# A change to a kernel

A Trainium2 kernel in raw Bass. Each change is traced through the code before it is run; then its result is given, and at the end why.

## The inputs

From the reference program:

~~~python
D_MODEL = 1024
BATCH = 1
SEQ = 512
DEPTH = 1
HEAD_DIM = 64
ROPE_DIM = HEAD_DIM // 4
ROPE_THETA = 500000.0
DIFF_HEADS = 4
DIFF_V_DIM = 2 * HEAD_DIM
NSA_HEADS = 8
NSA_KV_HEADS = 2
NSA_GROUP = NSA_HEADS // NSA_KV_HEADS
N_BRANCH = 3
CMP_BLOCK = 32
CMP_STRIDE = 16
CMP_HIDDEN = 4 * HEAD_DIM
SEL_BLOCK = 64
SEL_TOP_N = 16
WINDOW = 512
D_FF = 2816
Q_BLOCK = 128
SEL_Q_CHUNK = 64
MIX_WIDTH = DIFF_HEADS * DIFF_V_DIM + NSA_HEADS * HEAD_DIM
IN_SIZES = (DIFF_HEADS * 2 * HEAD_DIM, DIFF_HEADS * 2 * HEAD_DIM, DIFF_HEADS * DIFF_V_DIM,
            NSA_HEADS * HEAD_DIM) + (NSA_KV_HEADS * HEAD_DIM,) * 6 + (NSA_HEADS * N_BRANCH,)
IN_WIDTH = sum(IN_SIZES)
EPS = 1e-6
NEG_INF = -1e30
FORCE_SCORE = 1e9
DEPTH_2 = 2
N_MEM = 256
MIX_WIDTH_2 = D_MODEL
MEM_HEADS = 4
MEM_WIDTH = MEM_HEADS * HEAD_DIM
MAIN_WIDTH = MIX_WIDTH_2 - MEM_WIDTH
SB_HEADS = MAIN_WIDTH // HEAD_DIM
CONV_WIDTH = 3
D_FF_2 = -(-8 * D_MODEL // (3 * 256)) * 256
N_A_LAYERS = DEPTH_2 // 2
def setup_inputs(seed=0):
    out = dict(first_inputs(seed))
    for name, value in second_inputs(seed + 1).items():
        if name != "x":
            out[name + "_2"] = value
    return out
def setup_inputs(seed=0):
    import zlib
    import numpy as np
    out = dict(_drawn_inputs(seed))
    spreads = {}
    factors = {'lambda_k1': 8.0,
     'lambda_q2': 8.0,
     'cmp_pe_k': 8.0,
     'mix_norm_2': 3.147,
     'kv_norm_2': 37.273,
     'ffn_norm_2': 4.401,
     'mem_norm_2': 8.0,
     'final_norm_2': 8.23}
    for name, (base, spread) in spreads.items():
        noise = np.random.default_rng([zlib.crc32(name.encode()), seed]).standard_normal(out[name].shape)
        drawn = base * np.exp(spread * noise) if base else spread * noise
        out[name] = jnp.asarray(drawn.astype(out[name].dtype))
    for name, factor in factors.items():
        out[name] = (out[name] * factor).astype(out[name].dtype)
    return out
~~~

## The kernel

This version passes the check below. Parts that the changes do not touch are left out, as marked.

~~~python
from contextlib import ExitStack
import numpy as np
import concourse.bass as bass
from concourse import mybir
P = 128
S = 512
NT = S // P
D = 1024
KC = D // P
FF = 2816
FC = FF // P
M = 256
DH = 64
# ... lines 14 to 16 left out
NCMP = 31
# ... lines 18 to 20 left out
RING = 4
# ... lines 22 to 26 left out
U0 = {}
_u = 0
for _name, _n in PARTS:
    U0[_name] = _u
# ... lines 31 to 42 left out
K_ONE, K_NEG, K_TRI, K_ID, K_COS, K_SIN, K_ROW = 0, 128, 256, 384, 512, 1024, 1536
NCONST = K_ROW + 32
B_ID, B_CAUSAL, B_STRICT, B_CMP = 0, 128, 256, 384
# ... lines 46 to 49 left out
NIDX, SQ0, ADD0 = {}, {}, {}
_q = _a = 0
for _i, (_name, _n) in enumerate(NORMS):
    NIDX[_name], SQ0[_name], ADD0[_name] = _i, _q, _a
    _q += _n
    _a += max(_n - 1, 0)
PROJ = {
# ... lines 57 to 69 left out
    if part not in MEM_BESIDE or slot < 4:
# ... lines 71 to 78 left out
    return slots.index(slot) if slot in slots else None
OUT_ORDER = {"out1": tuple(range(KC)), "outA": (0, 1, 2, 3, 4, 6, 7, 5), "outB": (6, 7, 0, 1, 2, 3, 4, 5)}
# ... lines 81 to 83 left out
JOBS = {}
_t = _f = _tf = _rf = 0
for _part, _units in PROJ.items():
    JOBS[_part] = []
# ... lines 88 to 98 left out
        elif _kind in ROTARY:
# ... lines 100 to 107 left out
XN = {n: i for i, n in enumerate(
# ... lines 109 to 148 left out
    for part in ("mix1", "mixA", "mixB"):
# ... lines 150 to 162 left out
EVENTS = {part: attention_events(qs) for part, qs in ATT.items()}
QUADS = [x for part in ("mix1", "mixA", "mixB") for x in ATT[part]]
SUB_AT = 6
TILE_END = {t: n for n, t in enumerate(t for t, x in enumerate(ATT["mix1"]) if x["end"] and t >= 4)}
# ... lines 167 to 173 stand in the diff
LAG_T = 4
SB_AHEAD = 4
LAG_V = 6
SBANKS = 6
def program(nc, xT, memT, wstream, small, consts, constsb, out):
    F, R, BF = mybir.dt.float32, mybir.dt.float32r, mybir.dt.bfloat16
    ALU, ACT, AX = mybir.AluOpType, mybir.ActivationFunctionType, mybir.AxisListType
    ctx = ExitStack()
    with ctx:
        def sb(name, shape, dt=F):
            return ctx.enter_context(nc.sbuf_tensor(name, shape, dt))
        def sem(name):
            return ctx.enter_context(nc.semaphore(name))
        X = sb("X", [P, KC, S])
        XH = sb("XH", [P, KC, S], R)
        XL = sb("XL", [P, KC, S], R)
        W = sb("WORK", [P, FC, S])
        RAW = sb("RAW", [P, RING, D])
        WH = sb("WH", [P, RING, KC, P], R)
        WL = sb("WL", [P, RING, KC, P], R)
        HH = sb("HH", [P, 2, S], R)
        HL = sb("HL", [P, 2, S], R)
        RSTD = sb("RSTD", [P, S])
        LNV = sb("LNV", [P, S])
        SQ = sb("SQ", [P, 2, S])
        TMP = sb("TMP", [P, 2, S])
        Y0 = sb("Y0", [P, S])
# ... lines 201 to 203 left out
        PT = sb("PT", [P, 2, S])
        CST = sb("CST", [P, NCONST])
        CSB = sb("CSB", [P, NCONSTB], BF)
        SM = sb("SM", [P, NSMALL])
        MK = sb("MK", [P, 2, 2, M])
        MV = sb("MV", [P, 2, 2, M])
# ... lines 210 to 212 left out
        GATE = sb("GATE", [P, NT, 24])
        LAM = sb("LAM", [P, 8])
        HID = sb("HID", [P, 2, 2, 2 * NCMP])
# ... lines 216 to 218 left out
        RSTDM = sb("RSTDM", [P, M])
        LT = sb("LT", [P, 2, S])
        PS = ctx.enter_context(nc.psum_tensor("PS", [P, 8, S], F))
        Q = W
        V_DIFF = W[:, 14:18, :]
        V_SEL = W[:, 18, :].rearrange("p (t c) -> p t c", t=NT)
        V_WIN = W[:, 19, :].rearrange("p (t c) -> p t c", t=NT)
        V_SB = W[:, 14:20, :].rearrange("p a b -> p (a b)").rearrange("p (t c) -> p t c", t=NT)
        ASLOT = [PB[:, 2, :], PB[:, 3, :], W[:, 20, :], W[:, 21, :]]
        LSLOT = [PB[:, 0, :], PB[:, 1, :], LT[:, 0, :], LT[:, 1, :]]
        ESLOT = [PT[:, 0, :], PT[:, 1, :], TMP[:, 0, :], TMP[:, 1, :]]
        PSLOT = [PB[:, m, :] for m in range(4)] + [W[:, 20, :], W[:, 21, :], Y0[:, :], ACC[:, :]]
        Z = W[:, 16:20, :].rearrange("p a b -> p (a b)").rearrange("p (t c) -> p t c", t=2)[:, :, 0:S + 2]
        BH = HH[:, :, :].rearrange("p a b -> p (a b)")[:, 0:16 * 2 * NCMP].rearrange("p (l n) -> p l n", l=16)
        BL = HL[:, :, :].rearrange("p a b -> p (a b)")[:, 0:16 * 2 * NCMP].rearrange("p (l n) -> p l n", l=16)
        BT = PT[:, :, :].rearrange("p a b -> p (a b)")[:, 0:16 * 2 * NCMP]
        ONES, NEGS, TRI = CST[:, K_ONE:K_ONE + P], CST[:, K_NEG:K_NEG + P], CST[:, K_TRI:K_TRI + P]
        IDF = CST[:, K_ID:K_ID + P]
        COS, SIN = CST[:, K_COS:K_COS + S], CST[:, K_SIN:K_SIN + S]
        MEM_IN = W[:, 0:4, :].rearrange("p a b -> p (a b)")
# ... lines 239 to 245 stand in the diff
            if stage.startswith("mem"):
                c, r = 4 + k // 2, slice((k % 2) * M, (k % 2 + 1) * M)
                return XH[:, c, r], XL[:, c, r]
            return XH[:, k, 0:cols], XL[:, k, 0:cols]
        def gain(name, k):
            return SM[:, GCOL[name] + k:GCOL[name] + k + 1]
# ... lines 252 to 255 left out
        xd_ready, xp_ready = sem("xd_ready"), sem("xp_ready")
        y_copied = sem("y_copied")
# ... lines 258 to 263 left out
        unit_done = sem("unit_done")
        sq_ready = sem("sq_ready")
        sq_added = sem("sq_added")
        ssq_done = sem("ssq_done")
        ln_done = sem("ln_done")
        rstd_ready = sem("rstd_ready")
        sub_ready = sem("sub_ready")
        xh_ready = sem("xh_ready")
        xn_ready = sem("xn_ready")
# ... lines 273 to 275 left out
        gu_free = sem("gu_free")
        h_ready = sem("h_ready")
        hk_hi = sem("hk_hi")
        hk_ready = sem("hk_ready")
# ... lines 280 to 285 stand in the diff
        rotated = [sem(f"rotated{i}") for i in range(2)]
        turned = sem("turned")
        roped = sem("roped")
        qk_done = sem("qk_done")
# ... lines 290 to 312 left out
        def sb_cols(t, width):
            at = (t // 8 % 2) * (P, 2 * P, 0, 0)[t % 8 // 2]
            return slice(at, at + width)
        SBSTEPS = [(2 * c + r, j) for c in range(6) for j in range(NT - 1, -1, -1) for r in range(2)]
# ... lines 317 to 324 stand in the diff
            own = X_ON_DVE[part]
            a = sum(len(X_ON_DVE[p]) for p in POSTS[:POSTS.index(part)])
            if k in own:
                eng.wait_ge(xd_ready, a + own.index(k) + 1)
            else:
                eng.wait_ge(xp_ready, KC * POSTS.index(part) - a + k + 1 - sum(n < k for n in own))
        def mem_piece(k):
            return MEM_IN[:, k * M:(k + 1) * M]
# ... lines 333 to 363 left out
        def _(pool):
            def split_unit(v, i=None):
                s = v % RING
                pool.wait_ge(hi_done, v + 1 if i is None else i * RING + (v + 1))
                pool.tensor_tensor(WL[:, s, :, :].rearrange("p a b -> p (a b)"), RAW[:, s, :],
                                   WH[:, s, :, :].rearrange("p a b -> p (a b)").bitcast(F),
                                   ALU.subtract).then_inc(split_ready, 1)
            def split_units(a, b):
                v = a
                while v < b and v % RING:
                    split_unit(v)
                    v += 1
                turns = (b - v) // RING
                if turns:
                    with pool.Fori(0, turns) as i:
                        for s in range(RING):
# ... lines 380 to 395 stand in the diff
                    pool.wait_ge(sb_hi, t + 1)
# ... lines 397 to 414 stand in the diff
            split_units(U0["outB"] + RING, NLOAD)
        @block.scalar
        def _(act):
            def round_unit(v, i=None):
# ... lines 419 to 423 left out
                else:
                    act.wait_ge(loaded[(v // 2) % LOADS], n if i is None else i * 16 + n)
                act.activation(WH[:, v % RING, :, :].rearrange("p a b -> p (a b)"), RAW[:, v % RING, :],
                               ACT.Copy).then_inc(hi_done, 1)
            def unit(u, i=None):
                act.wait_ge(unit_done, u + 1 if i is None else i * RING + (u + 1))
            def tables():
                act.preload_act_table_set("natural_log_exp_and_others")
            def round_x(src, gain_name, ready, chunks=range(KC)):
                for k in chunks:
                    ready(k)
                    act.activation(split_x(gain_name, k)[0], src(k), ACT.Copy, scale=gain(gain_name, k)
                                   ).then_inc(xh_ready, 1)
            def squares(name, src, n, ready=None, after=None):
                for k in range(n):
                    if ready:
                        ready(k)
                    if k >= 2:
                        act.wait_ge(sq_added, ADD0[name] + max(k - 2, 1))
                    act.activation(SQ[:, k % 2, :], src(k), ACT.Square).then_inc(sq_ready, 1)
                    if after:
                        after(k)
            def rstd(name, n, bank, dst=None, cols=S):
                act.wait_ge(ssq_done, NIDX[name] + 1)
                ln = LNV[:, :] if dst is None else dst
                act.activation(ln, PS[:, bank, 0:cols], ACT.Ln, bias=EPSB[:, 0:1],
                               scale=1.0 / (n * P)).then_inc(ln_done, 1)
                act.wait_ge(ln_done, NIDX[name] + 1)
# ... lines 452 to 458 stand in the diff
                    act.dma_start(MEM_IN, memT).then_inc(mem_in, 16)
                elif 2 <= n < 6:
                    act.wait_ge(mem_in, 16 * (l + 1))
                    for k in (2 * n - 4, 2 * n - 3):
                        act.activation(split_x("mem", k)[0], mem_piece(k), ACT.Copy, scale=gain("mem", k)
                                       ).then_inc(xh_ready, 1)
                elif n == 6 and l == 0:
                    act.activation(MEM_SQ, MEM_IN, ACT.Square).then_inc(mem_sq, 1)
            def pre_norm(name, ready, before_last=None, chunks=range(KC), middle=None, late=None):
                def x(k):
                    return X[:, k, :]
                def wait(k):
                    if k == KC - 1 and before_last:
                        before_last()
                    ready(k)
                round_x(x, name, wait, chunks)
                if middle:
                    middle()
                squares(name, x, KC)
# ... lines 478 to 517 stand in the diff
                    if n < KC - 1:
                        act.wait_ge(xh_used, (KC - 1) * XH_USERS.index(part) + n + 1)
                    else:
                        refill(part, 1, KC - 1)
                    act.wait_ge(x_ready, KC * XU[stage] + k + 1)
                return ready
            def gate_up(l):
                u0 = U0[f"gu{l}"]
                def step(f, slot, i=None):
                    u = u0 + 2 * f
                    unit(u, i)
                    round_unit(u + RING, i)
                    n = FC * l + f + 1
                    act.wait_ge(g_scaled, n if i is None else i * 2 + n)
                    if f >= 2:
                        act.wait_ge(h_ready, n - 2 if i is None else i * 2 + (n - 2))
                    act.activation(SQ[:, slot, :], TMP[:, slot, :], ACT.Silu).then_inc(silu_done, 1)
# ... lines 535 to 541 left out
                for k in range(2):
                    act.wait_ge(h_ready, FC * l + k + 1)
                    act.activation(HH[:, k, :], W[:, k, :], ACT.Copy).then_inc(hk_hi, 1)
                step(FC - 2, 0)
                step(FC - 1, 1)
            def down(l):
# ... lines 548 to 566 left out
            def refill(part, n, off=0):
                for u in range(U0[part] + off, U0[part] + off + n):
                    unit(u)
                    round_unit(u + RING)
            def exps(y):
                for j in range(2 if y["kind"] == "diff" else 1):
                    s, n, q = y["s"] + j, y["n"], y["p"] // 4
                    act.wait_ge(nmax_ready, s + 1)
                    if j:
                        dst = TMP[:, y["m"] % 2, 0:n]
                        if y["p"] >= 2:
                            act.wait_ge(p_ready, y["p"] - 1)
                    else:
                        dst = PSLOT[4 * (q % 2) + y["m"]][:, 0:n]
# ... lines 581 to 629 left out
            def turn(x):
                act.wait_ge(flipped, x["c"])
                src = PS[:, flip_bank(x), :].rearrange("p (t c) -> p t c", t=NT)
                j = x["j"]
                func = ACT.Copy
                if x["kind"] == "mv":
                    dst, src = MV[:, j // 2, :, (j % 2) * P:(j % 2 + 1) * P], src[:, 0:2, :]
                elif x["kind"] == "dv":
                    dst = V_DIFF[:, :, j * P:(j + 1) * P]
                elif x["kind"] == "vs":
                    dst = V_SEL
                elif x["kind"] == "vw":
                    dst = V_WIN
                elif x["kind"] == "sv":
                    dst = V_SB[:, :, j * P:(j + 1) * P]
                else:
                    dst, src, func = GATE[:, :, :], src[:, :, 0:24], ACT.Sigmoid
                act.activation(dst, src, func).then_inc(turned, 1)
# ... lines 648 to 669 left out
            def project(part):
                jobs = JOBS[part]
# ... lines 672 to 708 left out
            def next_input(part, closed):
# ... lines 710 to 715 left out
                for k in chunks:
                    if k < KC - 1:
                        act.wait_ge(xh_used, (KC - 1) * XH_USERS.index(part) + k + 1)
                    if part == "projB":
                        act.activation(XH[:, k, :], X[:, k, :], ACT.Copy, scale=gain("kv", k)).then_inc(xh_ready, 1)
                    else:
# ... lines 722 to 725 left out
                        act.activation(XH[:, k, :], W[:, k, :], ACT.Copy).then_inc(xh_ready, 1)
# ... lines 727 to 732 left out
            round_x(lambda k: X[:, k, :], "ff1_pre", x_loaded, range(2))
            round_unit(1)
            pre_norm("ff1_pre", x_loaded, chunks=range(2, KC), middle=lambda: (round_unit(2), round_unit(3)))
            act.wait_ge(lam_sum, 1)
            act.activation(LAM[:, 2:4], PS[:, 6, 0:2], ACT.Exp).then_inc(lam_exp, 1)
            act.activation(SUMS[:, :, :].rearrange("p a b -> p (a b)"), CST[:, K_NEG:K_NEG + 2 * P],
                           ACT.Copy).then_inc(sums_ready, 1)
# ... lines 740 to 748 stand in the diff
            act.activation(KCT[:, 0:NCMP], PS[:, 6, 0:NCMP], ACT.Copy).then_inc(cmp_taken, 1)
            act.activation(VC[0:NCMP, :], PS[0:NCMP, 7, 0:P], ACT.Copy).then_inc(cmp_taken, 1)
            attention("mix1")
            split_tile(NT - 1)
            post_norm("mix_post", "out1")
            pre_norm("ff2_pre", x_normed("out1"))
# ... lines 755 to 763 stand in the diff
            pre_norm("ffnA", xh_left("outA", "mixA"))
            gate_up(2)
            down(2)
            tables()
            pre_norm("mixB", x_updated("ffnA"), lambda: refill("down2", 2, FC - 2))
# ... lines 769 to 782 left out
            round_o(OUT_ORDER["outB"], lambda k: act.wait_ge(sb_o, k + 1) if k < 6 else
# ... lines 784 to 793 left out
        def _(pe):
            def three(o, wh, wl, xh, xl, start, stop):
                pe.matmul(o, wh, xh, start=start, stop=False)
                pe.matmul(o, wh, xl, start=False, stop=False)
                return pe.matmul(o, wl, xh, start=False, stop=stop)
            def have(u, i=None):
                pe.wait_ge(split_ready, u + 1 if i is None else i * RING + (u + 1))
            def features(u, bank, stage, cols=S, first=False, i=None, release=False):
                have(u, i)
                for k in range(KC):
                    if first:
                        pe.wait_ge(xn_ready, KC * XN[stage] + k + 1)
                    mm = three(PS[:, bank, 0:cols], WH[:, u % RING, k, :], WL[:, u % RING, k, :],
                               *split_x(stage, k, cols), k == 0, k == KC - 1)
# ... lines 808 to 814 stand in the diff
                    if k == 0 or n == 0:
                        if (u, bank) == units[0] and not alone:
                            for v, _ in units:
                                have(v)
                        elif alone:
# ... lines 820 to 825 stand in the diff
                               *split_x(stage, k), k == 0, k == KC - 1)
# ... lines 827 to 852 stand in the diff
                    pe.wait_ge(sq_ready, SQ0[name] + 1)
                    src = SQ[:, 0, :]
                else:
                    pe.wait_ge(sq_added, ADD0[name] + KC - 1)
                    src = ACC[:, :]
                pe.matmul(PS[:, bank, :], ONES, src, start=True, stop=True).then_inc(ssq_done, 1)
            def gate_up(l, stage):
                u0 = U0[f"gu{l}"]
                n = SIDE[stage]
                side_by_side([(u0 + j, j) for j in range(n)], stage, 2 if stage == "ff1" else 0)
                for j in range(n, 4):
                    if j == SSQ_AT[stage]:
# ... lines 865 to 867 left out
                        if l == 0:
                            pe.wait_ge(lam_prod, 1)
                            pe.matmul(PS[:, 6, 0:2], ONES, LAM[:, 0:2], start=True, stop=True).then_inc(lam_sum, 1)
# ... lines 871 to 878 left out
            def down(l):
                u0 = U0[f"down{l}"]
                def step(k, order=range(KC), i=None):
# ... lines 882 to 884 left out
                    pe.wait_ge(hk_ready, n if i is None else i * RING + n)
                    for c in order:
                        if k == 0 and c == 0:
                            pe.wait_ge(gu_free, FC * (l + 1))
                        mm = three(PS[:, c, :], WH[:, u % RING, c, :], WL[:, u % RING, c, :],
                                   HH[:, k % 2, :], HL[:, k % 2, :], k == 0, False)
                    mm.then_inc(unit_done, 1)
                step(0, (4, 5, 6, 7, 0, 1, 2, 3))
                step(1)
                with pe.Fori(0, (FC - 2) // RING - 1) as i:
                    for s in range(RING):
                        step(2 + s, i=i)
                for k in range(FC - RING, FC - 2):
# ... lines 898 to 918 stand in the diff
            def flip(x):
                f = x["f"]
                pe.wait_ge(taken, x["t"] + 1)
                if x["kind"] == "sv" and x["j"] < 2:
# ... lines 923 to 926 left out
                for t in range(2 if x["kind"] == "mv" else NT):
                    mm = pe.transpose(PS[:, flip_bank(x), t * P:(t + 1) * P], turned_in[:, t * P:(t + 1) * P], IDF)
                mm.then_inc(flipped, 1)
            def compress(x):
                kv, t, u = int(x["kind"] == "w1v"), x["j"], x["u"]
                have(u)
                if t == 0:
# ... lines 934 to 936 left out
                    else:
                        pe.wait_ge(rstd_ready, NIDX["mix_pre"] + 1)
                for n in range(4):
# ... lines 940 to 945 left out
                    mm = pe.matmul(o, BH[:, l, :], wl, start=False, stop=l == 15)
                mm.then_inc(unit_done, 1)
            def hidden_turned(kv):
                pe.wait_ge(hid_raw, kv + 1)
                for hc in range(2):
                    mm = pe.transpose(PS[:, 7, hc * DH:hc * DH + 2 * NCMP],
# ... lines 952 to 965 left out
            def sb_tail(t):
# ... lines 967 to 970 left out
                for n in range(NT - j):
                    col, width, m = n * P, w - n * P, SUMS[:, 1 if n == 0 else 0, :]
                    for part in (XH, XL):
                        mm = pe.matmul(bank[:, col:w], m, part[:, (t - 2 * n) % 8, sb_cols(t - 2 * n, width)], start=False,
                                       stop=n == NT - j - 1 and part is XL, skip_group_check=True)
                mm.then_inc(sb_tri, 1)
# ... lines 977 to 991 left out
            def project(part, stage, norm=None):
                jobs = JOBS[part]
                side = SIDE.get(stage, 1)
                mem = JOBS[MEM_BY[part]] if part in MEM_BY else None
# ... lines 996 to 1005 stand in the diff
                    if side > 1 and i < side:
                        pass
                    elif "n" not in x:
                        compress(x)
                    else:
                        if x["free"] > 0:
                            pe.wait_ge(taken, x["free"])
                        if x["after"]:
# ... lines 1014 to 1016 left out
                        if part == "kv" and i == len(jobs) - 1:
                            pe.wait_ge(taken, jobs[i - 2]["t"] + 1)
# ... lines 1019 to 1029 left out
                    if k is not None:
                        if k == 0:
                            pe.wait_ge(taken, jobs[3]["t"] + 1)
# ... lines 1033 to 1049 left out
            def two_scores(part, ys):
# ... lines 1051 to 1055 left out
                for y in ys:
# ... lines 1057 to 1066 left out
                    mm = pe.matmul(PS[:, score_bank(y), 0:n], Q[r, c, i * P:(i + 1) * P], k, start=True,
# ... lines 1068 to 1072 left out
                for y in ys:
                    i = y["tile"]
                    if kind == "cmp":
                        mm = pe.matmul(PS[:, y["s"] % 4, 0:n], IDB, CSB[:, B_CMP + 32 * i:B_CMP + 32 * i + n],
                                       start=False, stop=True)
                    else:
                        mm = pe.matmul(PS[:, y["s"] % 4, n - P:n], IDB, CSB[:, B_CAUSAL:B_CAUSAL + P],
# ... lines 1080 to 1092 left out
            def transposes(x, b):
# ... lines 1094 to 1096 left out
                for y in x["members"]:
# ... lines 1098 to 1104 left out
                    mm = pe.transpose(PS[0:kp, 4 + e % 2, n * P:(n + 1) * P], src[:, b * P:b * P + kp], IDF)
                mm.then_inc(tr_done, 1)
            def values(part, x, b):
# ... lines 1108 to 1123 left out
                for g in range(2):
# ... lines 1125 to 1134 left out
                    mm = pe.matmul(o, v, PT[0:kp, e % 2, g * w:(g + 1) * w], start=start, stop=stop,
# ... lines 1136 to 1160 left out
            def output(part, stage):
                order = OUT_ORDER[part]
                for units in ((0, 1), (2,), (3,), (4,), (5,), (6,), (7,)):
                    for j in units:
                        have(U0[part] + j)
                    for n, k in enumerate(order):
# ... lines 1167 to 1169 left out
                        for j in units:
                            u = U0[part] + j
                            mm = three(PS[:, j, :], WH[:, u % RING, k, :], WL[:, u % RING, k, :],
# ... lines 1173 to 1188 left out
            for g in range(NG):
                n = slice(g * NCMP, (g + 1) * NCMP)
                for hc in range(2):
                    mm = pe.matmul(PS[0:NCMP, 7, g * DH:(g + 1) * DH], HID[:, 1, hc, n], w2[:, 1, hc, :],
# ... lines 1193 to 1230 left out
        def _(dve):
# ... lines 1232 to 1236 left out
            def low(stage, name, k, src):
                dve.wait_ge(xh_ready, KC * XN[stage] + k + 1)
                hi, lo = split_x(stage, k)
                dve.scalar_tensor_tensor(lo, src, gain(name, k), hi.bitcast(F),
                                         ALU.mult, ALU.subtract).then_inc(xn_ready, 1)
            def add_squares(name, chunks=range(1, KC)):
                for k in chunks:
                    dve.wait_ge(sq_ready, SQ0[name] + k + 1)
                    if k >= 2:
                        dve.wait_ge(sq_added, ADD0[name] + k - 1)
                    dve.tensor_tensor(ACC[:, :], SQ[:, 0, :] if k == 1 else ACC[:, :],
                                      SQ[:, k % 2, :], ALU.add).then_inc(sq_added, 1)
# ... lines 1249 to 1278 left out
            def down(l):
# ... lines 1280 to 1289 left out
                for k in range(2 + 2 * turns, FC - 1):
# ... lines 1291 to 1293 left out
                    if l < 2 and 16 <= k < 20:
                        for m in (2 * k - 32, 2 * k - 31):
                            low(f"mem{l}", "mem", m, mem_piece(m))
                if l == 0:
                    dve.wait_ge(mem_sq, 1)
# ... lines 1299 to 1305 stand in the diff
                dve.wait_ge(rstd_ready, NIDX[name] + 1)
                n = KC * POSTS.index(part)
                for k in range(KC + 2):
# ... lines 1309 to 1321 stand in the diff
                            dve.tensor_tensor(X[:, k, :], X[:, k, :], TMP[:, k % 2, :],
# ... lines 1323 to 1336 stand in the diff
                    if k < KC:
                        y_wait(dve, part, k)
                        dve.tensor_tensor(X[:, k, :], X[:, k, :], PS[:, k, :], ALU.add).then_inc(x_ready, 1)
                    if k >= 1 and stage:
                        low(stage, nxt, k - 1, X[:, k - 1, :])
                    elif k >= 2:
                        add_squares(nxt, chunks=(k - 1,))
                if stage:
                    add_squares(nxt)
            def rope(x):
                f = x["f"]
                dst = W[:, {"dq": 0, "nq": 4, "dk": 8, "ks": 12, "kw": 13}[x["kind"]] + x["j"], :]
                if x["c"] >= 2:
                    dve.wait_ge(roped, x["c"] - 1)
                dve.tensor_tensor(TMP[:, 0, :], SQ[:, f % 2, :], COS, ALU.mult).then_inc(dve_chain, 1)
# ... lines 1352 to 1354 left out
                dve.tensor_tensor(dst, TMP[:, 0, :], TMP[:, 1, :], ALU.add).then_inc(roped, 1)
# ... lines 1356 to 1369 left out
            def conv_take(x, bank):
                c, rs = x["j"], RSTD[:, :]
                dst = {"cg": W[:, 12 + c % 2, :], "cu": TMP[:, 0, :], "cb": TMP[:, 1, :]}[x["kind"]]
# ... lines 1373 to 1435 left out
            def project(part, norm):
                dve.wait_ge(rstd_ready, NIDX[norm] + 1)
                jobs = JOBS[part]
                rs = RSTD[:, :]
                for i, x in enumerate(jobs + [dict(kind="end")]):
                    kind, j = x["kind"], x.get("j")
                    last = i == len(jobs) - 1
# ... lines 1443 to 1447 left out
                    if "t" in x:
# ... lines 1449 to 1463 left out
                        else:
                            dst = {"kc": lambda: W[:, 20, :],
# ... lines 1466 to 1500 left out
            def scale(y):
# ... lines 1502 to 1514 left out
            def take(x):
# ... lines 1516 to 1518 left out
                if x["kind"] in ("diff", "mem"):
                    dst = W[:, y["chunk"], :]
                else:
                    dst = W[:, 4:8, y["tile"] * P:(y["tile"] + 1) * P]
# ... lines 1523 to 1556 left out
            def finish_heads(t):
# ... lines 1558 to 1561 left out
                if 0 <= h < 4:
                    dve.wait_ge(rstd_ready, NIDX[f"sub{h}"] + 1)
                    chain(dve.scalar_tensor_tensor(W[:, h, :], W[:, h, :], SM[:, C_SUB:C_SUB + 1], RSTD[:, :],
                                                   ALU.mult, ALU.mult))
                    dve.tensor_scalar(W[:, h, :], W[:, h, :], 1.0 - LAMBDA_INIT, None,
                                      ALU.mult).then_inc(sub_ready, 1)
# ... lines 1568 to 1572 left out
            dve.tensor_tensor(LAM[:, 0:2], SM[:, C_LAM:C_LAM + 2], SM[:, C_LAM + 2:C_LAM + 4],
                              ALU.mult).then_inc(lam_prod, 1)
            for name in ("ff1_post", "ff2_post"):
                g = SM[:, GCOL[name]:GCOL[name] + KC]
                chain(dve.tensor_scalar(g, g, 0.5, None, ALU.mult))
            for k in range(KC):
                low("ff1", "ff1_pre", k, X[:, k, :])
            add_squares("ff1_pre")
            dve.wait_ge(consts_in, 32)
            dve.tensor_copy(CSB[:, :], CSB_IN).then_inc(masks_ready, 1)
            dve.wait_ge(masks_ready, 1)
            dve.wait_ge(lam_exp, 1)
            chain(dve.tensor_tensor(LAM[:, 4:5], LAM[:, 3:4], LAM[:, 2:3], ALU.subtract))
# ... lines 1586 to 1592 stand in the diff
            chain(dve.tensor_tensor(g0, g0, CST[:, K_ROW:K_ROW + 32].rearrange("p (t h) -> p t h", t=NT),
                                    ALU.mult))
            attention("mix1")
            low_tile(NT - 1)
# ... lines 1597 to 1603 stand in the diff
            low_o("outA", (5,))
            add_y("outA", "ffnA", "ffnA")
            gate_up(2)
            down(2)
# ... lines 1608 to 1612 left out
            low_o("outB", OUT_ORDER["outB"])
# ... lines 1614 to 1617 left out
            dve.wait_ge(rstd_ready, NIDX["final"] + 1)
            for k in range(KC):
                dve.scalar_tensor_tensor(W[:, k, :], X[:, k, :], gain("final", k), RSTD[:, :],
                                         ALU.mult, ALU.mult).then_inc(out_ready, 1)
PRE = ["ff1_pre", "ff2_pre", "ffnA", "ffnB"]
POSTS = ["down0", "out1", "down1"]
POSTS_MEM = ["mem0", "mem1"]
MEM_BY = {"proj1": "mem0", "projA": "mem1"}
# ... lines 1626 to 1660 left out
def kernel(**inputs):
# ... lines 1662 to 1673 left out
    proj1 = np.stack([blocks[k][j] for k, j in PROJ["proj1"]])
# ... lines 1675 to 1722 left out
~~~

## The check

Each version is built for the chip and then run in the instruction-level simulator with its race detector on. The run must end, and the outputs must be finite and agree with the reference within bounds. A version can fail by a data race, a semaphore race, a deadlock, NaN or inf, wrong values, a read of memory that it has not written, or a refusal by the build. The simulator fills memory that was never written with NaN and refuses most reads of bytes that still belong to an earlier tile.

## Change 1, to the kernel above

~~~diff
--- before.py
+++ after.py
@@ -167,7 +167,9 @@
 LAG_C = 2
 HID_TURN = [("kw", 0), ("nq", 2)]
 POOL_X_AT = 2
-X_ON_DVE = {"down0": (0, 2, 4, 6), "out1": (0,), "down1": (0, 2, 4, 6)}
+X_ON_DVE = {"down0": tuple(range(KC)), "out1": (0,), "down1": tuple(range(KC))}
+Y_ORDER = {"down0": (5, 6, 7, 0, 1, 2, 3, 4), "down1": (5, 6, 7, 0, 1, 2, 3, 4)}
+XBANK = (0, 1, 2, 3, 4, 7, 5, 6)
 LASTX = (0, 0, KC - 1, KC - 1)
 SIDE = {"ff1": 2, "proj1": 2, "ff2": 2, "projA": 2, "ffnA": 2, "projB": 2, "kv": 2, "ffnB": 2}
 SSQ_AT = {"ff1": 3, "proj1": 3, "ff2": 3, "projA": 3, "ffnA": 3, "projB": 3, "ffnB": 3}
@@ -239,7 +241,7 @@
         MEM_SQ = W[:, 4:8, :].rearrange("p a b -> p (a b)")
         MEM_ACC = W[:, 8, 0:M]
         MEM_V = [W[:, 5, j * M:(j + 1) * M] for j in range(2)]
-        YC = {k: W[:, 11 + k, :] for k in (1, 2, 3)}
+        YC = {k: W[:, 7 + k, :] for k in (5, 6, 7)}
         CSB_IN = W[:, 8:10, :].rearrange("p a b -> p (a b)")[:, 0:NCONSTB]
         IDB = CSB[:, B_ID:B_ID + P]
         def split_x(stage, k, cols=S):
@@ -280,6 +282,7 @@
         last_hi, last_ready = sem("last_hi"), sem("last_ready")
         y_done = sem("y_done")
         y0_done = sem("y0_done")
+        xc_done = sem("xc_done")
         y_scaled = sem("y_scaled")
         taken = sem("taken")
         flipped = sem("flipped")
@@ -317,8 +320,10 @@
         def y_wait(eng, part, k):
             if part.startswith("out"):
                 eng.wait_ge(unit_done, U0[part] + k + 1)
-            elif k < KC - 1:
-                eng.wait_ge(y_done, (KC - 1) * int(part[-1]) + k + 1)
+                return
+            n = Y_ORDER[part].index(k) if part in Y_ORDER else k
+            if n < KC - 1:
+                eng.wait_ge(y_done, (KC - 1) * int(part[-1]) + n + 1)
             else:
                 eng.wait_ge(unit_done, U0[part] + FC)
         def x_wait(eng, part, k):
@@ -380,16 +385,13 @@
                             split_unit(v + s, i)
                 for v in range(v + turns * RING, b):
                     split_unit(v)
-            def update_x(part, units=()):
-                units = list(units)
+            def update_x(part):
                 for k in range(KC):
                     if k in X_ON_DVE[part]:
                         continue
                     pool.wait_ge(y_scaled, KC * POSTS.index(part) + k + 1)
                     pool.tensor_tensor(X[:, k, :], X[:, k, :], TMP[:, k % 2, :],
                                        ALU.add).then_inc(xp_ready, 1)
-                    if units:
-                        split_unit(units.pop(0))
             def low_softplus(a, b):
                 for t, (h, j) in list(enumerate(SBSTEPS))[a:b]:
                     w = S - j * P
@@ -397,18 +399,9 @@
                     pool.tensor_tensor(XL[:, t % 8, sb_cols(t, w)], LSLOT[t % 4][:, 0:w],
                                        XH[:, t % 8, sb_cols(t, w)].bitcast(F),
                                        ALU.subtract).then_inc(sb_lo, 1)
-            first = 0
-            for part, mem in (("down0", "mem0"), ("out1", None), ("down1", "mem1")):
-                if mem:
-                    u = U0[mem] + RING
-                    split_units(first, u)
-                    update_x(part, (u, u + 1))
-                    first = u + 2
-                else:
-                    split_units(first, U0["gu1"] + POOL_X_AT)
-                    update_x(part)
-                    first = U0["gu1"] + POOL_X_AT
-            split_units(first, U0["outB"] + 2)
+            split_units(0, U0["gu1"] + POOL_X_AT)
+            update_x("out1")
+            split_units(U0["gu1"] + POOL_X_AT, U0["outB"] + 2)
             low_softplus(0, 8)
             split_units(U0["outB"] + 2, U0["outB"] + RING)
             low_softplus(8, len(SBSTEPS))
@@ -452,7 +445,7 @@
                 act.activation(RSTD[:, :] if dst is None else dst, ln, ACT.Exp,
                                scale=-0.5).then_inc(rstd_ready, 1)
             def rstd_mem():
-                rstd("mem", KC, 0, RSTDM[:, :], M)
+                rstd("mem", KC, 6, RSTDM[:, :], M)
             def mem_split(l, n):
                 if n == 0:
                     act.wait_ge(hk_ready, (FC - 1) * l + 8)
@@ -478,40 +471,55 @@
                 if late:
                     late()
                 rstd(name, KC, 7)
+            def pre_norm_mem(name, part, mem):
+                n = KC * POSTS_MEM.index(mem)
+                def copy_back(k):
+                    act.wait_ge(xn_ready, KC * XN["proj1" if mem == "mem0" else "projA"] + k + 1)
+                    act.activation(X[:, k, :], PS[:, XBANK[k], :], ACT.Copy).then_inc(xc_done, 1)
+                for k in range(KC):
+                    if k == 0:
+                        refill(mem, 1, 0)
+                    if k == 2:
+                        refill(mem, 1, 1)
+                    if k == 4:
+                        unit(U0[mem] + 3)
+                    x_wait(act, part, k)
+                    act.activation(XH[:, k, :], PS[:, XBANK[k], :], ACT.Copy, scale=gain(name, k)
+                                   ).then_inc(xh_ready, 1)
+                    if k:
+                        copy_back(k - 1)
+                copy_back(KC - 1)
+                refill(mem, 2, 2)
+                squares(name, lambda k: X[:, k, :], KC, lambda k: act.wait_ge(xc_done, n + k + 1))
+                for y in JOBS[mem][2:]:
+                    turn(y)
+                rstd(name, KC, 7)
             def post_norm(name, part):
                 def ready(k):
-                    if part.startswith("out"):
-                        refill(part, 1, k)
+                    refill(part, 1, k)
                     if k == 0:
-                        act.wait_ge(y0_done, POSTS.index(part) + 1)
-                    elif part.startswith("down"):
-                        y_wait(act, part, k)
-                def after(k):
-                    if part.startswith("down") and k in YC:
-                        act.activation(YC[k], PS[:, k, :], ACT.Copy).then_inc(y_copied, 1)
-                squares(name, lambda k: PS[:, k, :] if k else Y0[:, :], KC, ready, after=after)
+                        act.wait_ge(y0_done, 1)
+                squares(name, lambda k: PS[:, k, :] if k else Y0[:, :], KC, ready)
+                rstd(name, KC, 0)
+            def post_norm_mem(name, part):
+                order = Y_ORDER[part]
+                def after(n):
+                    if order[n] in YC:
+                        act.activation(YC[order[n]], PS[:, order[n], :], ACT.Copy).then_inc(y_copied, 1)
+                squares(name, lambda n: PS[:, order[n], :], KC, lambda n: y_wait(act, part, order[n]), after)
                 if part == "down0":
                     rstd_mem()
-                if part.startswith("down"):
-                    refill(part, 1, FC - 2)
-                rstd(name, KC, 0)
-                if part.startswith("down"):
-                    refill(part, 1, FC - 1)
+                refill(part, 1, FC - 2)
+                rstd(name, KC, 7)
+                refill(part, 1, FC - 1)
             def round_o(chunks, ready):
                 for k in chunks:
                     ready(k)
                     act.activation(XH[:, k, :], W[:, k, :], ACT.Copy).then_inc(xh_ready, 1)
             def x_updated(stage):
                 return lambda k: act.wait_ge(x_ready, KC * XU[stage] + k + 1)
-            def x_normed(part, mem=None):
-                def ready(k):
-                    if mem and k == 2:
-                        refill(mem, 1, 0)
-                    if mem and k == 4:
-                        refill(mem, 1, 1)
-                        unit(U0[mem] + 3)
-                    x_wait(act, part, k)
-                return ready
+            def x_normed(part):
+                return lambda k: x_wait(act, part, k)
             def xh_left(part, stage):
                 def ready(k):
                     n = OUT_ORDER[part].index(k)
@@ -740,9 +748,8 @@
             gate_up(0)
             down(0)
             tables()
-            post_norm("ff1_post", "down0")
-            pre_norm("mix_pre", x_normed("down0", "mem0"), middle=lambda: refill("mem0", 2, 2),
-                     late=lambda: [turn(y) for y in JOBS["mem0"][2:]])
+            post_norm_mem("ff1_post", "down0")
+            pre_norm_mem("mix_pre", "down0", "mem0")
             project("proj1")
             tables()
             act.wait_ge(cmp_done, 1)
@@ -755,9 +762,8 @@
             gate_up(1)
             down(1)
             tables()
-            post_norm("ff2_post", "down1")
-            pre_norm("mixA", x_normed("down1", "mem1"), middle=lambda: refill("mem1", 2, 2),
-                     late=lambda: [turn(y) for y in JOBS["mem1"][2:]])
+            post_norm_mem("ff2_post", "down1")
+            pre_norm_mem("mixA", "down1", "mem1")
             project("projA")
             round_o((5,), lambda k: act.wait_ge(conv_done, k + 1))
             refill("outA", KC - 1)
@@ -808,7 +814,7 @@
                     if release and k < KC - 1:
                         mm.then_inc(xh_used, 1)
                 mm.then_inc(unit_done, 1)
-            def side_by_side(units, stage, alone=0, join=0):
+            def side_by_side(units, stage, alone=0, join=0, copied=None):
                 steps = [(k, units[0]) for k in range(alone)] + [(k, x) for x in units[1:] for k in range(alone)]
                 steps += [(k, x) for k in range(alone, KC) for x in units]
                 for n, (k, (u, bank)) in enumerate(steps):
@@ -820,6 +826,8 @@
                             have(u)
                     if k == 0 and join and (u, bank) == units[1]:
                         pe.wait_ge(taken, join)
+                    if k == 0 and copied is not None:
+                        pe.wait_ge(xc_done, copied + bank + 1)
                     if (u, bank) == units[0]:
                         pe.wait_ge(xn_ready, KC * XN[stage] + k + 1)
                     mm = three(PS[:, bank, :], WH[:, u % RING, k, :], WL[:, u % RING, k, :],
@@ -827,26 +835,26 @@
                     if k == KC - 1:
                         mm.then_inc(unit_done, 1)
             def mem_units(part, norm):
+                copied = 3 * POSTS_MEM.index(part)
                 if part == "mem0":
-                    pe.wait_ge(y0_done, 1)
+                    pe.wait_ge(y_copied, 2)
                     pe.wait_ge(mem_sum, 1)
-                    pe.matmul(PS[:, 0, 0:M], ONES, MEM_ACC, start=True, stop=True).then_inc(ssq_done, 1)
+                    pe.matmul(PS[:, 6, 0:M], ONES, MEM_ACC, start=True, stop=True).then_inc(ssq_done, 1)
                 for j, x in enumerate(JOBS[part]):
                     u = x["u"]
                     have(u)
                     if j == 0:
                         pe.wait_ge(xn_ready, KC * XN[part] + KC)
-                    if j < 3:
-                        pe.wait_ge(y_copied, 3 * POSTS_MEM.index(part) + j + 1)
-                    else:
-                        pe.wait_ge(taken, JOBS[part][0]["t"] + 1)
+                    if j % 2 == 0:
+                        pe.wait_ge(y_copied, copied + j // 2 + 1)
+                    if j == 2 and part == "mem0":
+                        pe.wait_ge(ln_done, NIDX["mem"] + 1)
                     for k in range(KC):
-                        mm = three(PS[:, 1 + j % 3, 0:M], WH[:, u % RING, k, :],
+                        mm = three(PS[:, 5 + j // 2, (j % 2) * M:(j % 2 + 1) * M], WH[:, u % RING, k, :],
                                    WL[:, u % RING, k, :], *split_x(part, k), k == 0, k == KC - 1)
                         if j == 0 and k == 3:
-                            if part == "mem0":
-                                pe.wait_ge(ln_done, NIDX["mem"] + 1)
-                            ssq(norm, 0)
+                            pe.wait_ge(y_copied, copied + 3)
+                            ssq(norm, 7)
                     mm.then_inc(unit_done, 1)
             def ssq(name, bank):
                 if name.startswith("sub"):
@@ -898,21 +906,23 @@
                     step(k)
                 for k in (FC - 2, FC - 1):
                     have(u0 + k)
+                order = Y_ORDER.get(f"down{l}", range(KC))
                 for c in range(KC + LAG_C):
-                    for k, bank in ((FC - 2, c), (FC - 1, c - LAG_C)):
-                        if not 0 <= bank < KC:
+                    for k, n in ((FC - 2, c), (FC - 1, c - LAG_C)):
+                        if not 0 <= n < KC:
                             continue
+                        bank = order[n]
                         if k == FC - 1:
-                            if bank == 0:
+                            if n == 0:
                                 pe.wait_ge(last_ready, l + 1)
                             hi, lo = XH[:, LASTX[l], :], XL[:, LASTX[l], :]
                         else:
-                            if bank == 0:
+                            if n == 0:
                                 pe.wait_ge(hk_ready, (FC - 1) * (l + 1))
                             hi, lo = HH[:, k % 2, :], HL[:, k % 2, :]
                         mm = three(PS[:, bank, :], WH[:, (u0 + k) % RING, bank, :],
                                    WL[:, (u0 + k) % RING, bank, :], hi, lo, False, k == FC - 1)
-                        if bank == KC - 1:
+                        if n == KC - 1:
                             mm.then_inc(unit_done, 1)
                         elif k == FC - 1:
                             mm.then_inc(y_done, 1)
@@ -996,10 +1006,12 @@
                 if side > 1:
                     if jobs[0]["free"] > 0:
                         pe.wait_ge(taken, jobs[0]["free"])
-                    join = mem[3]["t"] + 1 if mem else max(jobs[1]["free"], 0)
+                    join = 0 if mem else max(jobs[1]["free"], 0)
+                    copied = KC * POSTS_MEM.index(MEM_BY[part]) if mem else None
                     side_by_side([(x["u"], x["bank"]) for x in jobs[:side]], stage,
-                                 3 if mem else 2 if join else 0, join)
+                                 3 if mem else 2 if join else 0, join, copied)
                 if mem:
+                    pe.wait_ge(xc_done, copied + KC)
                     for y in mem[2:]:
                         flip(y)
                 for i, x in enumerate(jobs):
@@ -1299,7 +1311,7 @@
                     chain(dve.tensor_tensor(MEM_SQ[:, 0:4 * M], MEM_SQ[:, 0:4 * M], MEM_SQ[:, 4 * M:8 * M], ALU.add))
                     chain(dve.tensor_tensor(MEM_SQ[:, 0:2 * M], MEM_SQ[:, 0:2 * M], MEM_SQ[:, 2 * M:4 * M], ALU.add))
                     dve.tensor_tensor(MEM_ACC, MEM_SQ[:, 0:M], MEM_SQ[:, M:2 * M], ALU.add).then_inc(mem_sum, 1)
-            def post(name, part, stage, nxt, mem=None):
+            def post(name, part, stage, nxt):
                 y_wait(dve, part, 0)
                 dve.tensor_copy(Y0[:, :], PS[:, 0, :]).then_inc(y0_done, 1)
                 add_squares(name)
@@ -1309,13 +1321,7 @@
                     if k < KC:
                         if k >= 2:
                             x_wait(dve, part, k - 2)
-                        y = PS[:, k, :]
-                        if k == 0:
-                            y = Y0[:, :]
-                        elif mem and k in YC:
-                            dve.wait_ge(y_copied, 3 * POSTS_MEM.index(mem) + k)
-                            y = YC[k]
-                        dve.scalar_tensor_tensor(TMP[:, k % 2, :], y, gain(name, k),
+                        dve.scalar_tensor_tensor(TMP[:, k % 2, :], PS[:, k, :] if k else Y0[:, :], gain(name, k),
                                                  RSTD[:, :], ALU.mult, ALU.mult).then_inc(y_scaled, 1)
                         if k in X_ON_DVE[part]:
                             dve.wait_ge(y_scaled, n + k + 1)
@@ -1323,14 +1329,32 @@
                                               ALU.add).then_inc(xd_ready, 1)
                     if k >= 2:
                         low(stage, nxt, k - 2, X[:, k - 2, :])
-                    if mem and 1 <= k <= 4:
-                        take_mem(JOBS[mem][k - 1], k - 1)
                 add_squares(nxt)
-            def take_mem(x, j):
+            def post_mem(name, part, stage, nxt, mem):
+                add_squares(name)
+                dve.wait_ge(rstd_ready, NIDX[name] + 1)
+                n = KC * POSTS.index(part)
+                for k in range(KC + 1):
+                    if k < KC:
+                        y, bank = PS[:, k, :], PS[:, XBANK[k], :]
+                        if k in YC:
+                            dve.wait_ge(y_copied, 3 * POSTS_MEM.index(mem) + k - 4)
+                            y = YC[k]
+                        dve.scalar_tensor_tensor(bank, y, gain(name, k), RSTD[:, :],
+                                                 ALU.mult, ALU.mult).then_inc(y_scaled, 1)
+                        dve.wait_ge(y_scaled, n + k + 1)
+                        dve.tensor_tensor(bank, X[:, k, :], bank, ALU.add).then_inc(xd_ready, 1)
+                    if k >= 1:
+                        low(stage, nxt, k - 1, PS[:, XBANK[k - 1], :])
+                    if k in (2, 4):
+                        for j in (k - 2, k - 1):
+                            take_mem(JOBS[mem][j], j, JOBS[mem][k - 1])
+                add_squares(nxt)
+            def take_mem(x, j, last):
                 dve.wait_ge(rstd_ready, NIDX["mem"] + 1)
-                dve.wait_ge(unit_done, x["u"] + 1)
+                dve.wait_ge(unit_done, last["u"] + 1)
                 dst = MK[:, x["j"] // 2, x["j"] % 2, :] if x["kind"] == "mk" else MEM_V[x["j"] % 2]
-                dve.tensor_tensor(dst, RSTDM[:, :], PS[:, 1 + j % 3, 0:M],
+                dve.tensor_tensor(dst, RSTDM[:, :], PS[:, 5 + j // 2, (j % 2) * M:(j % 2 + 1) * M],
                                   ALU.mult).then_inc(taken, 1)
             def add_y(part, stage, nxt):
                 for k in range(KC + 1):
@@ -1586,7 +1610,7 @@
             chain(dve.tensor_scalar(LAM[:, 6:7], LAM[:, 4:5], LAMBDA_INIT, None, ALU.subtract))
             gate_up(0)
             down(0)
-            post("ff1_post", "down0", "proj1", "mix_pre", "mem0")
+            post_mem("ff1_post", "down0", "proj1", "mix_pre", "mem0")
             project("proj1", "mix_pre")
             dve.wait_ge(turned, FLIPS[JOBS["proj1"][8]["f"]]["c"])
             g0 = GATE[:, :, :].rearrange("p t (h b) -> p t h b", b=3)[:, :, :, 0]
@@ -1597,7 +1621,7 @@
             post("mix_post", "out1", "ff2", "ff2_pre")
             gate_up(1)
             down(1)
-            post("ff2_post", "down1", "projA", "mixA", "mem1")
+            post_mem("ff2_post", "down1", "projA", "mixA", "mem1")
             for s in range(2):
                 chain(dve.memset(Z[:, s, 0:2], 0.0))
             project("projA", "mixA")
~~~

### Trace

1. Hunks in order.
 - `X_ON_DVE` now holds all 8 chunks for down0/down1. `Y_ORDER` and `XBANK` are new.
 - `YC` becomes chunks 5, 6, 7 at W[12..14].
 - Semaphore `xc_done` is added.
 - `y_wait` maps through `Y_ORDER`.
 - Pool: `update_x` runs only for out1, and the splits become one long run.
 - `rstd_mem` reads bank 6.
 - ACT: `pre_norm_mem` and `post_norm_mem` are new, and `post_norm` is reduced to out1.
 - PE: `side_by_side` gets `copied`; `mem_units` moves to banks 5, 6, 7; the tail of `down` follows `Y_ORDER`; flips wait on `xc_done`.
 - DVE: `post_mem` works in PSUM, and `take_mem` takes pairs.

2. Tail of `down`. Order is 5,6,7,0,1,2,3,4. At c=0, FC-2 goes to bank 5. At c=2, FC-1 goes to bank 5 and gives y_done 1. At c=9, FC-1 goes to bank 4 (n=7) and gives unit_done. FC-2 gives unit_done at n=7, c=7. `y_wait` for chunk 5 has n=0 and waits y_done 7l+1; chunk 4 has n=7 and waits unit_done U0+22. Down2 keeps the natural order on both sides, with base 14. The counts agree.

3. `post_norm_mem`. ACT squares bank 5 and copies it to W[12] (y_copied 1), then bank 6 (2) and bank 7 (3), then squares banks 0..4. W[12..14] are the same three rows the old YC used, and hidden chunks 12..14 were consumed long before the tail. DVE `add_squares` only touches SQ and ACC.

4. PE `mem_units`, mem0. Is bank 6 free for the memory norm sum? `pe.wait_ge(y_copied, 2)` follows ACT's square and copy of bank 6. Job 0 writes bank 5 after y_copied 1. At k=3, `ssq(norm, 7)` waits y_copied 3 and the seventh sq_added, so bank 7 has been read. Job 1 uses the other half of bank 5. Its `start=True` clears bits over the whole bank, but job 0 is complete and the Trainium skill (PSUM page) says that data is left alone. Job 2 writes bank 6 after y_copied 2 and after `ln_done` for "mem", which is ACT's read of that bank. For mem1, copied=3, giving waits 4, 5 and 6, which match the second round of copies.

5. Is there a cycle between the norms and the weights? ACT waits for the mem ssq, which PE issues first; it needs y_copied 2 and mem_sum. mem_sum comes from DVE at the end of `down`, before `add_squares`. ACT then refills FC-2, giving mem unit 2. It waits for the post ssq, issued inside mem unit 0, whose weights were rounded during `down`. It then refills FC-1, giving mem unit 3. Pool does nothing but split here, so units 2 and 3 arrive. No cycle.

6. DVE `post_mem`, first trip. It waits rstd_ready, so ACT has read all banks and the ln of bank 7. k=0: PS[0] is scaled in place, y_scaled is waited on, X[0] is added, xd_ready 1. The wait covers the same-engine read-after-write. k=1: bank 1, then `low` of bank 0, which waits xh_ready. ACT raised that after `x_wait` on xd_ready, so the in-place add is complete.

7. Middle trips. k=2: takes of jobs 0 and 1 wait for job 1's unit, so PE has left bank 5. k=4: takes of jobs 2 and 3 wait for unit 3, so PE has left bank 6. k=5: y=W[12], output bank 7, whose ln was read before rstd_ready. k=6: y=W[13], output bank 5. k=7: y=W[14], output bank 6. Does anything still read banks 5 or 6? Only the takes did, earlier on DVE's own queue, and the later waits on y_scaled separate them. The old Y of 5, 6, 7 lives in YC; `y_copied` thresholds are k-4 = 1, 2, 3.

8. ACT beside DVE on one bank? ACT reads bank XBANK[k] for XH after xd_ready k+1; DVE meanwhile may scale chunk k+1 in another bank. DVE `low` of k reads it after xh_ready. `copy_back(k)` waits xn_ready for k, so it follows `low`. The three readings are serial, and no two engines share a bank. `copy_back` writes X[k] after DVE read X[k] for the add. `squares` waits xc_done n+k+1, which covers ACT's own write.

9. Can ACT and DVE block each other? At k, ACT needs xd k+1, then for `copy_back(k-1)` needs `low(k-1)`, which DVE issues in trip k after add k. That `low` needs xh k, already issued. At k=4, ACT waits for mem unit 3, which needs only PE and Pool. DVE trip 4 issues add 4 and `low(3)` before its takes. At k=2, `refill(mem,1,1)` waits for mem unit 1. All are satisfied by PE work that precedes `side_by_side`. XH 4..7 hold the memory split; the wait on unit 3 before XH[4] protects them.

10. PE `side_by_side`. alone=3, so each unit's weights are awaited at that unit's own k=0 step. Those are proj units 0 and 1, rounded at k=0 and k=2. It waits `copied + bank + 1`, where copied is 0 or 8. For banks 0 to 4 this is exactly the copy-back of the chunk in that bank. For bank 5 it would be one too low (chunk 6 needs 7). The job banks are in left-out lines. The old code protected the first two units only by the `join` on units[1] against mem banks 1..3, which fits low banks. Flips and later jobs follow `xc_done` copied+8, so every bank is drained there.

11. Counters. xd_ready: down0 gives 8, out1 gives 1, down1 starts at 9; `x_wait` computes a=0, 8, 9. Pool for out1: 8-8+k+1-1 = k, so chunk 1 waits for 1, the first xp_ready. y_scaled keeps 8 per part, so Pool's 8+k+1 holds. y0_done now rises only in out1, matching the wait of 1 and its removal from `mem_units`. xc_done has a single producer, ACT, in order.

12. Operands. The scale op has at most one PSUM tensor input; the add reads X in SBUF and one bank; `low` reads one bank plus `hi` in SBUF. Outputs to PSUM are fp32. All are legal under the one-PSUM-input rule of the PSUM page.

13. Pool order. `split_units(0, gu1+2)` never waits on X. `update_x("out1")` then runs at its old place, and the rest splits on. Removing the interleaved updates removes only waits that had producers on Pool itself; DVE now supplies xd_ready for those chunks.

14. Next norm in bank 7. PE's `ssq` waits for all squares of X, which wait for all copy-backs including chunk 5 in bank 7. ACT turns the flips before `rstd(…, 7)`; the flips need only takes and copy-backs, both complete without that rstd.

15. Weighing. No fault found in printed lines. The riskiest access is PE overwriting the PSUM banks that hold X, closed by `pe.wait_ge(xc_done, copied + bank + 1)` and `copied + KC`, assuming low job banks. The forecast is a pass.

Verdict before the run: it passes the check (chance of passing: 83 in 100).

### Result

The version passed the check. It also gave the right result on a Trainium2 chip.

## Why change 1 passed

A near version failed with a data race:

~~~text
PsumBankConflict: PSUM bank conflict (core 0): DVE READ(PS) and the earlier Activation READ(PS) both use PSUM bank 0, partitions 0-31, and nothing orders them: the earlier instruction is Activation instruction #162 and engine DVE is only synchronized with Activation instructions through #161.
Prior Instruction I-617 : ACT Activation out=[dt.float32@X_set:[[4096, 128], [1, 512]]] in=[dt.float32@PS_set:[[4096, 128], [1, 512]], 0, 1, 0] func=ActivationFunctionType.Copy  update:S[xc_done]++1
[cut]
~~~

From that version to this one:

~~~diff
--- before.py
+++ after.py
@@ -474,4 +474,7 @@
             def pre_norm_mem(name, part, mem):
                 n = KC * POSTS_MEM.index(mem)
+                def copy_back(k):
+                    act.wait_ge(xn_ready, KC * XN["proj1" if mem == "mem0" else "projA"] + k + 1)
+                    act.activation(X[:, k, :], PS[:, XBANK[k], :], ACT.Copy).then_inc(xc_done, 1)
                 for k in range(KC):
                     if k == 0:
@@ -484,5 +487,7 @@
                     act.activation(XH[:, k, :], PS[:, XBANK[k], :], ACT.Copy, scale=gain(name, k)
                                    ).then_inc(xh_ready, 1)
-                    act.activation(X[:, k, :], PS[:, XBANK[k], :], ACT.Copy).then_inc(xc_done, 1)
+                    if k:
+                        copy_back(k - 1)
+                copy_back(KC - 1)
                 refill(mem, 2, 2)
                 squares(name, lambda k: X[:, k, :], KC, lambda k: act.wait_ge(xc_done, n + k + 1))
~~~

The tightest place is the PSUM bank that holds the updated X. Three accesses read it: ACT's scaled copy to `XH`, DVE's `low`, and ACT's plain copy to `X`. `low` starts on `xh_ready`, so it follows the first ACT read. In the near version the plain copy came straight after that read with no wait, while `low` was free to run on the same bank. The message names this kind of pair: a DVE read and the Activation Copy into `X` that updates `xc_done`, both on bank 0. DVE was synchronized only through Activation #161 and the copy is #162. #161 is likely the `XH` activation, and the DVE read is likely `low` for chunk 0.

Here `copy_back` first runs `act.wait_ge(xn_ready, ... + k + 1)`, the count that `low` raises, so the copy follows DVE's read. It is called for k - 1 after `XH[k]` is issued, so ACT has work while `low` runs. DVE's trip k touches another bank for its new chunk.

The deciding rule is in the message and on the PSUM page: two engines on one bank and quadrant must be ordered, read against read included. PE's later overwrite is held by `xc_done`. The pass covers the simulator and one chip result.

The trace in hindsight. Step 8 decided it: "copy_back(k) waits xn_ready for k, so it follows low" is exactly what the near version lacked.

Step 13 is false: "removes only waits that had producers on Pool itself". The removed wait is on `y_scaled`, which DVE raises. Step 1's "one long run" is also false: two `split_units` calls surround `update_x("out1")`. Step 14's "need only takes and copy-backs" is false: PE issues the flips after `side_by_side`, which also waits for weights and `xn_ready` up to 8; none of these needs that rstd.

Step 10 rested on left-out job banks, and its reading of the old `join` was a guess. Its sum is right: bank 5 holds chunk 6, needing 7 where the wait gives 6. The pass shows no such fault met; the banks stay unprinted.

To carry over. When an intermediate moves into PSUM and two engines read it, check that every pair of reads of one bank and quadrant by different engines is ordered, including a second read added on the first reader's queue after it has signalled the other engine.
